# Layered trunk of windowed attention and rotary retention, with final RMS norm

A Trainium2 kernel in Tile, and a series of changes to it. Each change is traced through the code, then its result is given.

Each layer normalises 128-row pieces of the input, transposes them on TensorE into split fp16 `hT` tiles, and projects them in four groups per layer over 512-row blocks with `dense_T` and `dense_V`. Sliding-window attention with a relative bias, and a rotary retention with a running state, read those projections; `wout` projects the result back and adds the residual, and the last layer ends in an RMS norm. The code is woven from Python generators: `run` advances one dense block, calls `tick()` for work deferred by `later`, advances the previous block's attention by one step, and pulls background steps from the first-in-first-out list `bg`. Pools give each tag a fixed number of slots, for example three for `bias`, `wh` and `wl`, four for `w4`, five for `gt` and two for the PSUM tag `dense`. The semaphores come from the tracked accesses, and a tile's first write waits until its tag has a free slot.

## The inputs

The reference program's inputs, by name, type and shape:

~~~text
x: float32 [1, 2048, 1024]
positions: int32 [2048]
norm_gain: float32 [2, 1024]
w_in: float32 [2, 1024, 4096]
w_out: float32 [2, 1024, 1024]
rel_bias: float32 [2, 8, 513]
final_gain: float32 [1024]
~~~

## The kernel

This version passes the check below.

~~~python
from contextlib import ExitStack
import concourse.bass as bass
import concourse.tile as tile
from concourse import mybir
from concourse.masks import make_identity
from concourse._compat import with_exitstack
F16 = mybir.dt.float16
BF16 = mybir.dt.bfloat16
F32 = mybir.dt.float32
I32 = mybir.dt.int32
AF = mybir.ActivationFunctionType
ALU = mybir.AluOpType
AX = mybir.AxisListType
PSUM = bass.MemoryType.PSUM
DRAM = bass.MemoryType.DRAM
P = 128
EPS = 1e-6
HALF_PI = 1.5707963267948966
RELW = 767
NEG = -1e20
LN_PSC = 10 * 0.6931471805599453
@with_exitstack
def hybrid_trunk(ctx: ExitStack, tc: tile.TileContext, x, pos, gain, gcol, w_in, w_out, rel, fgain,
                 invf, dmask, dcol, out):
    nc = tc.nc
    SEQ, D = x.shape
    DEPTH = w_in.shape[0]
    KT = D // P
    NT = SEQ // P
    NS = SEQ // 512
    NSW = 4
    act, dve, pool, pe, sp = nc.scalar, nc.vector, nc.gpsimd, nc.tensor, nc.sync
    cp = ctx.enter_context(tc.tile_pool(name="cp", bufs=1))
    b1 = ctx.enter_context(tc.tile_pool(name="b1", bufs=1))
    b2 = ctx.enter_context(tc.tile_pool(name="b2", bufs=2))
    b3 = ctx.enter_context(tc.tile_pool(name="b3", bufs=3))
    hp = ctx.enter_context(tc.tile_pool(name="hp", bufs=NS))
    w4 = ctx.enter_context(tc.tile_pool(name="w4", bufs=4))
    gp = ctx.enter_context(tc.tile_pool(name="gp", bufs=5))
    dp = ctx.enter_context(tc.tile_pool(name="dp", bufs=1, space=DRAM))
    psD = ctx.enter_context(tc.tile_pool(name="psD", bufs=2, space=PSUM))
    psS = ctx.enter_context(tc.tile_pool(name="psS", bufs=1, space=PSUM))
    psR = ctx.enter_context(tc.tile_pool(name="psR", bufs=4, space=PSUM))
    warm = cp.tile([P, 1], F32, tag="warm", name="warm")
    pool.memset(warm, 0.0)
    act.activation(warm, warm, AF.Exp)
    ones = cp.tile([P, 1], BF16, tag="ones", name="ones")
    pool.memset(ones, 1.0)
    ident = cp.tile([P, P], F32, tag="ident", name="ident")
    make_identity(nc, ident)
    mhalf = cp.tile([P, 1], F32, tag="mhalf", name="mhalf")
    pool.memset(mhalf, -0.5)
    invf_sb = cp.tile([P, 1], F32, tag="invf", name="invf_sb")
    gsb = cp.tile([P, DEPTH * KT], F32, tag="gsb", name="gsb")
    dcs = cp.tile([P, 12], F32, tag="dcs", name="dcs")
    y_d = [dp.tile([P, D], F32, tag=f"y_d{t}", name=f"y_d{t}") for t in range(NT)]
    x_d = [dp.tile([P, D], F32, tag=f"x_d{t}", name=f"x_d{t}") for t in range(NT)]
    tab_d = [dp.tile([2, P, 512], F32, tag=f"tab{n}", name=f"tab{n}") for n in range(NS)]
    TWO_PI = 6.283185307179586
    P1 = TWO_PI * 4096.0
    PA, PB, PC, PD = 25600.0, 134.0, 1.921875, 84.0 / 16384.0
    PE_ = P1 - PA - PB - PC - PD
    QA = 6.28125
    QB = round((TWO_PI - QA) * 2.0 ** 21) / 2.0 ** 21
    QC = TWO_PI - QA - QB
    MAGIC = 12582912.0
    PI_CL = 3.14159250259399414
    def tables(ns, wks):
        for n, wk in zip(ns, wks):
            ang, k, r, k2 = (wk[:, i, :] for i in range(4))
            pi = k2.bitcast(I32)
            for hf in range(2):
                o = n * 512 + hf * 256
                sp.dma_start(pi[hf * 64:(hf + 1) * 64, :], pos[None, o:o + 256].to_broadcast([64, 256]))
            def mulsub(dst, kk, c):
                dve.scalar_tensor_tensor(out=dst, in0=kk, scalar=-c, in1=dst, op0=ALU.mult, op1=ALU.add)
            def rnd(dst, src, mul):
                dve.tensor_scalar(dst, src, mul, MAGIC, op0=ALU.mult, op1=ALU.add)
                dve.tensor_scalar(dst, dst, -MAGIC, None, op0=ALU.add)
            dve.tensor_copy(ang, pi)
            dve.tensor_scalar(ang, ang, invf_sb[:, 0:1], None, op0=ALU.mult)
            rnd(k, ang, 1.0 / P1)
            for c in (PA, PB, PC):
                mulsub(ang, k, c)
            yield
            dve.tensor_scalar(k2, k, -(PD + PE_), None, op0=ALU.mult)
            dve.tensor_tensor(k2, k2, ang, op=ALU.add)
            rnd(k2, k2, 1.0 / TWO_PI)
            mulsub(ang, k2, QA)
            mulsub(ang, k, PD)
            yield
            mulsub(ang, k2, QB)
            mulsub(ang, k, PE_)
            mulsub(ang, k2, QC)
            yield
            dve.tensor_scalar(ang, ang, PI_CL, -PI_CL, op0=ALU.min, op1=ALU.max)
            dve.tensor_scalar(k, ang, HALF_PI, -TWO_PI, op0=ALU.is_gt, op1=ALU.mult)
            dve.tensor_tensor(k, k, ang, op=ALU.add)
            dve.tensor_scalar(k, k, HALF_PI, PI_CL, op0=ALU.add, op1=ALU.min)
            yield
        for wk in wks:
            ang, k, r, k2 = (wk[:, i, :] for i in range(4))
            act.activation(r, ang, AF.Sin)
            act.activation(k2, k, AF.Sin)
            dve.tensor_scalar(ang, r, -1.0, None, op0=ALU.mult)
        yield
        for n, wk in zip(ns, wks):
            ang, k, r, k2 = (wk[:, i, :] for i in range(4))
            for hf in range(2):
                sl = slice(hf * 64, hf * 64 + 64)
                cs = slice(hf * 256, hf * 256 + 256)
                sp.dma_start(tab_d[n][0, 0:64, cs], k2[sl, :])
                sp.dma_start(tab_d[n][0, 64:128, cs], k2[sl, :])
                sp.dma_start(tab_d[n][1, 0:64, cs], ang[sl, :])
                sp.dma_start(tab_d[n][1, 64:128, cs], r[sl, :])
            tab_done.add(n)
            yield
    class St:
        pass
    def pow2_scale(mx, lo, nm):
        e = b2.tile([P, 1], I32, tag="p2e", name=f"e{nm}")
        s = b2.tile([P, 1], I32, tag="p2s", name=f"s{nm}", bufs=8)
        i = b2.tile([P, 1], I32, tag="p2i", name=f"i{nm}", bufs=24)
        dve.tensor_scalar(mx, mx, lo, None, op0=ALU.max)
        dve.tensor_scalar(e, mx.bitcast(I32), 0x7F800000, None, op0=ALU.bitwise_and)
        dve.tensor_scalar(i, e, float(14 << 23), None, op0=ALU.subtract)
        dve.tensor_scalar(s, e, -1.0, float(268 << 23), op0=ALU.mult, op1=ALU.add)
        return s.bitcast(F32), i.bitcast(F32)
    def norm_scale(sq, nm, ig=None, k=14):
        e = b2.tile([P, 1], I32, tag="p2e", name=f"e{nm}")
        s = b2.tile([P, 1], I32, tag="p2s", name=f"s{nm}", bufs=8)
        i = b2.tile([P, 1], I32, tag="p2i", name=f"i{nm}", bufs=24)
        dve.tensor_scalar(e, sq.bitcast(I32), 24, 23, op0=ALU.logical_shift_right, op1=ALU.logical_shift_left)
        dve.tensor_scalar(s, e, -1.0, float((190 + k) << 23), op0=ALU.mult, op1=ALU.add)
        dve.tensor_scalar(i, e, float((64 - k) << 23), None, op0=ALU.add)
        if ig is not None:
            dve.tensor_tensor(i.bitcast(F32), i.bitcast(F32), ig, op=ALU.mult)
        return s.bitcast(F32), i.bitcast(F32)
    gains = {}
    def gain_load(l):
        g = gains[l]
        g.b = cp.tile([P, D], F32, tag="gb", name=f"gb{l}")
        sp.dma_start(g.b, gain[l:l + 1, :].to_broadcast([P, D]))
    def gain_scale(l):
        g = gains[l] = St()
        m = b2.tile([P, KT], F32, tag="gsq", name=f"gsq{l}")
        ss = b2.tile([P, 1], F32, tag="gss", name=f"gss{l}")
        gk = gsb[:, l * KT:(l + 1) * KT]
        dve.tensor_tensor_reduce(out=m, in0=gk, in1=gk, scale=1.0, scalar=0.0, op0=ALU.mult, op1=ALU.add, accum_out=ss)
        s_, i_ = norm_scale(allsum(lowp(ss, f"g{l}"), f"g{l}", 2.0 ** -60), f"g{l}", None, -1)
        g.i = b2.tile([P, 1], F32, tag="gi", name=f"gi{l}")
        g.m = b2.tile([P, 1], F32, tag="gm", name=f"gm{l}")
        g.e = b2.tile([P, 1], F32, tag="ge", name=f"ge{l}")
        dve.tensor_copy(g.i, i_)
        dve.scalar_tensor_tensor(out=g.m, in0=g.i, scalar=2.0 ** -20 / D, in1=g.i, op0=ALU.mult, op1=ALU.mult)
        dve.scalar_tensor_tensor(out=g.e, in0=g.i, scalar=2.0 ** -20 * EPS, in1=g.i, op0=ALU.mult, op1=ALU.mult)
    def mul_cols(tag, a, b, c, nm, bufs=4):
        t_ = b2.tile([P, 1], F32, tag=tag, name=f"{tag}{nm}", bufs=bufs)
        pool.tensor_scalar(t_, a, c, None, op0=ALU.mult)
        if b is not None:
            pool.tensor_tensor(t_, t_, b, op=ALU.mult)
        return t_
    hT = {}
    ring = {}
    def rms(xt, m, e, nm, junk, on_dve=False):
        ss = b2.tile([P, 1], F32, tag="ss", name=f"ss{nm}")
        if on_dve:
            dve.tensor_tensor_reduce(out=junk, in0=xt, in1=xt, scale=1.0, scalar=0.0, op0=ALU.mult, op1=ALU.add,
                                     accum_out=ss)
        else:
            act.activation(junk, xt, AF.Square, accum_out=ss)
        dve.tensor_scalar(ss, ss, m, e, op0=ALU.mult, op1=ALU.add)
        rs = b2.tile([P, 1], F32, tag="rs", name=f"rs{nm}")
        pool.tensor_tensor(rs, ss, mhalf, op=ALU.pow)
        return rs
    def norm(l, t, xt, sq_dve=False, mul_dve=False):
        n, a = divmod(t, 4)
        if a == 0:
            hT[l, n] = (hp.tile([P, KT, 512], F16, tag="hTh", name=f"hTh{l}_{n}"),
                        hp.tile([P, KT, 512], F16, tag="hTl", name=f"hTl{l}_{n}"))
        hh, hl = (h_[:, :, a * P:(a + 1) * P] for h_ in hT[l, n])
        nm = f"n{l}_{t}"
        rs = rms(xt if sq_dve else xt.rearrange("p (k c) -> p k c", c=P), gains[l].m, gains[l].e, nm,
                 psS.tile([P, D], F32, tag="S", name=f"pj{nm}") if sq_dve else hh, sq_dve)
        yield
        if mul_dve:
            dve.scalar_tensor_tensor(out=xt, in0=xt, scalar=rs[:, 0:1], in1=gains[l].b, op0=ALU.mult, op1=ALU.mult)
        else:
            act.activation(xt, xt, AF.Copy, scale=rs[:, 0:1])
            yield
            pool.tensor_tensor(xt, xt, gains[l].b, op=ALU.mult)
        yield
        transpose_split(xt, hh, hl, nm)
        yield
    def transpose_split(src, dh, dl, nm):
        for h in range(2):
            k0, k1 = h * KT // 2, (h + 1) * KT // 2
            pt = psR.tile([P, KT // 2, P], F32, tag="small", name=f"pt{nm}_{h}")
            for kt in range(k0, k1):
                pe.transpose(pt[:, kt - k0, :], src[:, kt * P:(kt + 1) * P], ident)
            act.activation(dh[:, k0:k1, :], pt, AF.Copy)
            dve.tensor_tensor(dl[:, k0:k1, :], pt, dh[:, k0:k1, :], op=ALU.subtract)
    TSEC = (0, 1, 4, 5)
    VSEC = (2, 6, 3, 7)
    def load_sec(src, nm, halves=False):
        v = src.rearrange("(k p) c -> p k c", p=P)
        if not halves:
            st = w4.tile([P, KT, P], F32, tag="w4", name=f"st{nm}")
            sp.dma_start(st, v)
            return [(st, 0, KT)]
        h = KT // 2
        st = [b2.tile([P, h, P], F32, tag=("rot2", "rot3")[i], name=f"st{nm}_{i}") for i in range(2)]
        for i in range(2):
            sp.dma_start(st[i], v[:, i * h:(i + 1) * h, :])
        return [(st[i], i * h, (i + 1) * h) for i in range(2)]
    keep = tc.keep_in_program_order
    def sumsq(sts, nm, dst):
        m1 = b2.tile([P, len(sts)], F32, tag="m1", name=f"m1{nm}", bufs=4)
        for i, (st, k0, k1) in enumerate(sts):
            act.activation(st if dst is None else dst[:, k0:k1, :], st, AF.Square, accum_out=m1[:, i:i + 1])
        if len(sts) == 2:
            dve.tensor_tensor(m1[:, 0:1], m1[:, 0:1], m1[:, 1:2], op=ALU.add)
        return m1[:, 0:1]
    def lowp(m1, nm):
        mb = b2.tile([P, 1], BF16, tag="mb", name=f"mb{nm}", bufs=4)
        dve.tensor_copy(mb, m1)
        return mb
    def allsum(mb, nm, lo=2.0 ** -60):
        ps = psR.tile([P, 512], F32, tag="small", name=f"ms{nm}")
        pe.matmul(ps[:, 0:1], ones.to_broadcast([P, P]), mb, start=True, stop=True)
        m2 = b2.tile([P, 1], F32, tag="m2", name=f"m2{nm}")
        dve.tensor_scalar(m2, ps[:, 0:1], lo, None, op0=ALU.max)
        return m2
    def convert(sts, dh, dl, s_, on_pool=False):
        for (st, k0, k1) in sts:
            act.activation(dh[:, k0:k1, :], st, AF.Copy, scale=s_[:, 0:1])
        yield
        for (st, k0, k1) in sts:
            if on_pool:
                pool.tensor_scalar(st, st, s_[:, 0:1], None, op0=ALU.mult)
                pool.tensor_tensor(dl[:, k0:k1, :], st, dh[:, k0:k1, :], op=ALU.subtract)
            else:
                dve.scalar_tensor_tensor(out=dl[:, k0:k1, :], in0=st, scalar=s_[:, 0:1], in1=dh[:, k0:k1, :],
                                         op0=ALU.mult, op1=ALU.subtract)
        yield
    class Grp:
        tdone = 0
        vdone = 0
    class Sections:
        def __init__(self, l, s, g, halves=False):
            g.msk = b2.tile([P, P], F32, tag="msk", name=f"msk{l}_{s}")
            sp.dma_start(g.msk, dmask[:, s, :])
            self.l, self.s, self.g, self.halves = l, s, g, halves
            self.nm = f"T{l}_{s}"
            self.sts, self.sq, self.iv, self.sv = [], [None] * 4, [None] * 4, [None] * 4
            g.h = b3.tile([P, 4, KT, P], F16, tag="wh", name=f"wh{self.nm}")
            g.l = b3.tile([P, 4, KT, P], F16, tag="wl", name=f"wl{self.nm}")
        def load(self, j):
            o = TSEC[j] * 512 + self.s * P
            self.sts.append(load_sec(w_in[self.l, :, o:o + P], f"{self.nm}{j}", self.halves))
        def square(self, j):
            nm = f"{self.nm}{j}"
            self.sq[j] = lowp(sumsq(self.sts[j], nm, self.g.h[:, j]), nm)
        def scale(self, j):
            nm = f"{self.nm}{j}"
            self.sv[j], self.iv[j] = norm_scale(allsum(self.sq[j], nm), nm, gains[self.l].i)
        def split(self, j):
            g, iv, nm = self.g, self.iv, self.nm
            yield from convert(self.sts[j], g.h[:, j], g.l[:, j], self.sv[j], (self.l, self.s, j) == (0, 0, 3))
            g.tdone = j + 1
            if j == 1:
                g.c = mul_cols("c", iv[0], iv[1], 2.0 ** 9, nm)
                g.nc = mul_cols("nc", g.c, None, -1.0, nm)
                g.ci = b2.tile([P, 1], F32, tag="ci", name=f"ci{nm}", bufs=4)
                dve.reciprocal(g.ci, g.c)
            if j == 2:
                g.urq = mul_cols("urq", iv[2], None, 2.0 ** -10, nm)
            if j == 3:
                g.urk = mul_cols("urk", iv[3], None, 2.0 ** -10, nm)
    def prep_T(l, s, g, halves=False):
        w = Sections(l, s, g, halves)
        w.load(0)
        yield
        for j in range(4):
            if j < 3:
                w.load(j + 1)
            yield
            w.square(j)
            yield
            yield
            yield
            w.scale(j)
            yield from w.split(j)
    def prep_V(l, s, g):
        nm = f"V{l}_{s}"
        g.vh = b3.tile([P, KT, 512], F16, tag="wh", name=f"wh{nm}")
        g.vl = b3.tile([P, KT, 512], F16, tag="wl", name=f"wl{nm}")
        c0 = s * P
        sts = []
        def ld(j):
            o = VSEC[j] * 512 + c0
            sts.append(load_sec(w_in[l, :, o:o + P], f"{nm}{j}"))
        def cv(j, s_):
            return convert(sts[j], g.vh[:, :, j * P:(j + 1) * P], g.vl[:, :, j * P:(j + 1) * P], s_)
        ld(0)
        ld(1)
        yield
        iv = [None] * 3
        for j in range(2):
            yield
            m1 = lowp(sumsq(sts[j], f"{nm}{j}", g.vh[:, :, j * P:(j + 1) * P]), f"{nm}{j}")
            yield
            yield
            yield
            m = allsum(m1, f"{nm}{j}")
            sv, iv[j] = norm_scale(m, f"{nm}{j}", gains[l].i)
            yield from cv(j, sv)
            ld(2 + j)
        yield
        m2 = sumsq(sts[2], f"{nm}2", g.vh[:, :, 2 * P:3 * P])
        yield
        yield
        m3 = sumsq(sts[3], f"{nm}3", g.vh[:, :, 3 * P:4 * P])
        dve.tensor_tensor(m2, m2, m3, op=ALU.add)
        m2 = lowp(m2, f"{nm}2")
        yield
        yield
        yield
        m = allsum(m2, f"{nm}2")
        sv, iv[2] = norm_scale(m, f"{nm}2", gains[l].i)
        g.urv = mul_cols("urv", iv[1], None, 2.0 ** -10, nm)
        g.ugh = mul_cols("ugh", iv[2], None, 2.0 ** -11, nm)
        g.ka = mul_cols("ka", iv[0], iv[2], 2.0 ** -5, nm)
        gk = mul_cols("gqk", iv[2], dcs[:, 4 + s:5 + s], 2.0 ** -11, nm)
        dve.tensor_tensor(gk, gk, gk, op=ALU.mult)
        dve.reciprocal(gk, gk)
        g.ra = mul_cols("ra", gk, dcs[:, 8 + s:9 + s], 1.0, nm)
        g.re = mul_cols("re", gk, None, EPS, nm)
        yield from cv(2, sv)
        yield from cv(3, sv)
        g.vdone = 4
    def prep_Omax(l, go):
        nm = f"O{l}"
        mm = b2.tile([P, 1], F32, tag="omax", name=f"omax{nm}")
        st = load_sec(w_out[l, :, 0:P], f"{nm}m0")
        for j in range(KT):
            yield
            m1 = sumsq(st, f"{nm}m{j}", None)
            if j + 1 < KT:
                st = load_sec(w_out[l, :, (j + 1) * P:(j + 2) * P], f"{nm}m{j + 1}")
            if j == 0:
                dve.tensor_copy(mm, m1)
            else:
                dve.tensor_tensor(mm, mm, m1, op=ALU.add)
        mm = lowp(mm, nm)
        yield
        yield
        m = allsum(mm, nm)
        sv, iv = norm_scale(m, nm)
        go.os = b2.tile([P, 1], F32, tag="o_s", name=f"o_s{l}")
        go.oi = b2.tile([P, 1], F32, tag="o_i", name=f"o_i{l}")
        dve.tensor_copy(go.os, sv)
        dve.tensor_copy(go.oi, iv)
        yield
    def prep_O(l, c, g, go):
        nm = f"O{l}_{c}"
        g.vh = b3.tile([P, KT, 512], F16, tag="wh", name=f"wh{nm}")
        g.vl = b3.tile([P, KT, 512], F16, tag="wl", name=f"wl{nm}")
        sts = [load_sec(w_out[l, :, c * 512:c * 512 + P], f"{nm}0")]
        yield
        for j in range(4):
            if j < 3:
                o = c * 512 + (j + 1) * P
                sts.append(load_sec(w_out[l, :, o:o + P], f"{nm}{j + 1}"))
            yield from convert(sts[j], g.vh[:, :, j * P:(j + 1) * P], g.vl[:, :, j * P:(j + 1) * P], go.os)
    toep = {}
    NH = 4 * 2 * DEPTH
    rel_d = dp.tile([NH, RELW + 1], F32, tag="rel_d", name="rel_d")
    def rel_reverse():
        c8 = (RELW + 1) // P
        rl = w4.tile([P, D], F32, tag="w4", name="rl")
        rt = b1.tile([P, c8, NH], F32, tag="dT", name="rt")
        anti = b1.tile([P, P], F32, tag="ktok", name="anti")
        pool.memset(rl[0:NH, 0:RELW + 1], 0.0)
        pool.memset(anti, 0.0)
        pool.affine_select(out=anti, in_=anti, compare_op=ALU.not_equal, fill=1.0, base=1 - P, pattern=[[1, P]],
                           channel_multiplier=1)
        sp.dma_start(rl[0:NH, 0:RELW], rel)
        yield
        ps = psR.tile([P, c8, NH], F32, tag="small", name="rlt")
        for c in range(c8):
            pe.transpose(ps[:, c, :], rl[0:NH, c * P:(c + 1) * P], ident[0:NH, 0:NH])
        dve.tensor_copy(rt, ps)
        yield
        pr = psS.tile([P, 8, P], F32, tag="S", name="rlr")
        for c in range(c8):
            pe.matmul(pr[0:NH, c8 - 1 - c, :], rt[:, c, :], anti, start=True, stop=True)
        dve.tensor_copy(rl[0:NH, 0:RELW + 1], pr[0:NH, 0:c8, :].rearrange("p c i -> p (c i)"))
        sp.dma_start(rel_d, rl[0:NH, 0:RELW + 1])
        yield
    def bias_scratch(l, s):
        for hh in range(2):
            h = 2 * s + hh
            d = dp.tile([P * RELW], F32, tag=f"toep{l}_{h}", name=f"toep{l}_{h}")
            sp.dma_start(d.rearrange("(p w) -> p w", w=RELW),
                         rel_d[l * 8 + h:l * 8 + h + 1, 1:RELW + 1].to_broadcast([P, RELW]))
            toep[l, h] = d
        yield
    def bias_tiles(l, s, g):
        g.bias = []
        for hh in range(2):
            h = 2 * s + hh
            bt = b3.tile([P, 640], F32, tag="bias", name=f"bias{l}_{h}")
            sp.dma_start(bt, toep[l, h][127:127 + P * (RELW - 1)].rearrange("(p w) -> p w", w=RELW - 1)[:, 0:640])
            pool.memset(bt[64:128, 0:64], NEG)
            pool.memset(bt[0:64, 576:640], NEG)
            pool.tensor_scalar(bt, bt, g.ci[:, 0:1], None, op0=ALU.mult)
            g.bias.append(bt)
            yield
    pipe = []
    def flow(k=0):
        if len(pipe) > k:
            pipe.pop(0)()
    deferred = []
    def later(k, fn):
        deferred.append([k, fn])
    def tick():
        due = []
        for d in deferred:
            d[0] -= 1
            if d[0] <= 0:
                due.append(d)
        for d in due:
            deferred.remove(d)
            d[1]()
    def dense_T(l, s, n, g, st):
        hh, hl = hT[l, n]
        nm = f"{l}_{s}_{n}"
        st.tabc = b1.tile([P, 512], F32, tag="tabc", name=f"tabc{nm}")
        st.tabs = b1.tile([P, 512], F32, tag="tabs", name=f"tabs{nm}")
        def tab_load():
            while n not in tab_done:
                pull(1)
            sp.dma_start(st.tabc, tab_d[n][0])
            sp.dma_start(st.tabs, tab_d[n][1])
        def evacuate(j, ps):
            if j == 0:
                st.q = b2.tile([P, 2, 2, 512], F16, tag="q", name=f"q{nm}")
                qq = b1.tile([P, 2, 512], F16, tag="qq", name=f"qq{nm}")
                act.activation(qq[:, 0, :], ps, AF.Copy, scale=2.0 ** -16)
                dve.scalar_tensor_tensor(out=qq[:, 1, :], in0=ps, scalar=2.0 ** -16, in1=qq[:, 0, :], op0=ALU.mult,
                                         op1=ALU.subtract)
                for hx in range(2):
                    for half in range(2):
                        sp.dma_start(st.q[half * 64:half * 64 + 64, hx], qq[hx * 64:hx * 64 + 64])
            elif j == 1:
                st.k = b3.tile([P, 2, 512], F16, tag="k", name=f"k{nm}")
                kk = b1.tile([P, 2, 512], F16, tag="qq", name=f"kk{nm}")
                kh, kl = kk[:, 0, :], kk[:, 1, :]
                act.activation(kh, ps, AF.Copy, scale=2.0 ** -16)
                dve.scalar_tensor_tensor(out=kl, in0=ps, scalar=2.0 ** -16, in1=kh, op0=ALU.mult, op1=ALU.subtract)
                sp.dma_start(st.k[0:64, 0, :], kh[0:64, :])
                sp.dma_start(st.k[64:128, 1, :], kh[64:128, :])
                sp.dma_start(st.k[64:128, 0, :], kl[0:64, :])
                sp.dma_start(st.k[0:64, 1, :], kl[64:128, :])
            else:
                if j == 2 and first:
                    tab_load()
                u = g.urq if j == 2 else g.urk
                rot = b2.tile([P, 512], F32, tag=f"rot{j}", name=f"rot{nm}_{j}")
                act.activation(rot, ps, AF.Copy, scale=u[:, 0:1])
                def swap(rot=rot, j=j):
                    swp = b1.tile([P, 512], F32, tag="swp", name=f"swp{nm}_{j}")
                    sp.dma_start(swp[0:64, :], rot[64:128, :])
                    sp.dma_start(swp[64:128, :], rot[0:64, :])
                    def turn():
                        pool.tensor_tensor(rot, rot, st.tabc, op=ALU.mult)
                        pool.tensor_tensor(swp, swp, st.tabs, op=ALU.mult)
                        pool.tensor_tensor(rot, rot, swp, op=ALU.add)
                    later(3, turn)
                if j == 2:
                    st.rq = rot
                    swap()
                else:
                    st.rk = rot
                    later(2, swap)
        first = (l, s, n) == (0, 0, 0)
        if first:
            ps = [psD.tile([P, 512], F32, tag="dense", name=f"dT{nm}_{j}") for j in range(2)]
            for (j, a) in ((0, 0), (0, 1), (1, 0), (1, 1), (0, 2), (1, 2), (0, 3), (1, 3)):
                cs = slice(a * P, (a + 1) * P)
                m = 0
                for (w_, h_) in ((g.h, hh), (g.h, hl), (g.l, hh)):
                    for kt in range(KT):
                        pe.matmul(ps[j][:, cs], w_[:, j, kt, :], h_[:, kt, cs], start=(m == 0), stop=(m == 23))
                        m += 1
                if a == 3:
                    evacuate(j, ps[j])
                yield
        for j in range(2 if first else 0, 4):
            if j == 2 and not first:
                tab_load()
            ps = psD.tile([P, 512], F32, tag="dense", name=f"dT{nm}_{j}")
            while g.tdone <= j:
                pull(1)
            m = 0
            for kt in range(KT):
                for (w_, h_) in ((g.h, hh), (g.h, hl), (g.l, hh)):
                    pe.matmul(ps, w_[:, j, kt, :], h_[:, kt, :], start=(m == 0), stop=(m == 23))
                    m += 1
                    if m in (8, 16):
                        yield
            evacuate(j, ps)
            yield
    def dense_V(l, s, n, g, st):
        hh, hl = hT[l, n]
        nm = f"{l}_{s}_{n}"
        st.v = b3.tile([P, 4, 2, 129], F16, tag="v", name=f"v{nm}")
        pool.memset(st.v[:, :, :, 64:65], 1.0)
        st.rv, st.g = [], []
        while g.vdone < 4:
            pull(1)
        for a in range(4):
            ps = psD.tile([P, 512], F32, tag="dense", name=f"dV{nm}_{a}")
            m = 0
            for kt in range(KT):
                for (w_, h_) in ((g.vh, hh), (g.vl, hh), (g.vh, hl)):
                    pe.matmul(ps, h_[:, kt, a * P:(a + 1) * P], w_[:, kt, :], start=(m == 0), stop=(m == 23))
                    m += 1
                    if m in (8, 16):
                        yield
            rv = gp.tile([P, P], F32, tag="rv", name=f"rv{nm}_{a}")
            gt = gp.tile([P, 256], F32, tag="gt", name=f"gt{nm}_{a}")
            pv_ = ps[:, 0:P].rearrange("p (h d) -> p h d", h=2)
            vh_ = st.v[:, a, :, 0:64]
            act.activation(vh_, pv_, AF.Copy, scale=2.0 ** -16)
            act.activation(gt, ps[:, 256:512], AF.Tanh, scale=g.ugh[:, 0:1])
            act.activation(rv, ps[:, P:256], AF.Copy, scale=g.urv[:, 0:1])
            dve.scalar_tensor_tensor(out=st.v[:, a, :, 65:129], in0=pv_, scalar=2.0 ** -16, in1=vh_,
                                     op0=ALU.mult, op1=ALU.subtract)
            dve.scalar_tensor_tensor(out=gt, in0=gt, scalar=1.0, in1=ps[:, 256:512], op0=ALU.add, op1=ALU.mult)
            st.rv.append(rv)
            st.g.append(gt)
            yield
    def attention(l, s, n, g, st, prev):
        units = []
        for a in range(4):
            for hx in range(2):
                units.append((a, hx))
        ya = {}
        def qk(a, hx):
            u = St()
            u.a, u.hx = a, hx
            u.nm = f"{l}_{s}_{n}_{a}_{hx}"
            u.nb = nb = min(5, 4 * n + a + 1)
            u.w = w = nb * P
            u.kts = [(st if t // 4 == n else prev, t % 4) for t in range(4 * n + a + 1 - nb, 4 * n + a + 1)]
            S = psS.tile([P, 1024], F32, tag="S", name=f"S{u.nm}")
            cs = slice(a * P, (a + 1) * P)
            cuts = sorted({0, nb} | {j for j in range(nb) if u.kts[j] == (st, 0) or j == 4})
            for j0, j1 in zip(cuts, cuts[1:]):
                q_, a_ = u.kts[j0]
                k_ = q_.k[:, hx, a_ * P:(a_ + j1 - j0) * P]
                o = S[:, j0 * P:j1 * P]
                pe.matmul(o, st.q[:, hx, 0, cs], k_, start=True, stop=False)
                pe.matmul(o, st.q[:, hx, 1, cs], k_, start=False, stop=True)
            v = b2.tile([P, 640], F32, tag="sc", name=f"sc{u.nm}")[:, 0:w]
            m = b2.tile([P, 1], F32, tag="mq", name=f"mq{u.nm}")
            dve.tensor_tensor_reduce(out=v, in0=S[:, 0:w], in1=g.bias[hx][:, 640 - w:640], scale=1.0, scalar=-3.0e38,
                                     op0=ALU.add, op1=ALU.max, accum_out=m)
            dve.tensor_scalar(m, m, g.nc[:, 0:1], LN_PSC, op0=ALU.mult, op1=ALU.add)
            act.activation(v, v, AF.Exp, bias=m[:, 0:1], scale=g.c[:, 0:1])
            pq = b2.tile([P, 1280], F16, tag="pq", name=f"pq{u.nm}")
            act.activation(pq[:, 0:w], v, AF.Copy)
            pool.tensor_tensor(pq[:, w:2 * w], v, pq[:, 0:w], op=ALU.subtract)
            u.p = b2.tile([P, 10, P], F16, tag="pT", name=f"pT{u.nm}")[:, 0:2 * nb, :]
            later(1, lambda: sp.dma_start_transpose(out=u.p, in_=pq[:, 0:2 * w]))
            return u
        def pv(u):
            t = 4 * n + u.a
            o = psR.tile([P, 512], F32, tag="small", name=f"o{u.nm}")
            for b, (q_, a_) in enumerate(u.kts):
                v_ = q_.v[:, a_, u.hx, :]
                pe.matmul(o[:, 0:65], u.p[:, b, :], v_[:, 0:65], start=(b == 0), stop=False)
                pe.matmul(o[:, 0:64], u.p[:, b, :], v_[:, 65:129], start=False, stop=False)
                pe.matmul(o[:, 0:65], u.p[:, u.nb + b, :], v_[:, 0:65], start=False, stop=(b == u.nb - 1))
            def out_():
                rl = b2.tile([P, 1], F32, tag="rl", name=f"rl{u.nm}")
                dve.reciprocal(rl, o[:, 64:65])
                dve.tensor_tensor(rl, rl, g.ka, op=ALU.mult)
                if u.hx == 0:
                    ya[u.a] = b2.tile([P, P], F32, tag="ya", name=f"ya{u.nm}")
                y = ya[u.a]
                vs = slice(u.hx * 64, u.hx * 64 + 64)
                dve.scalar_tensor_tensor(out=y[:, vs], in0=o[:, 0:64], scalar=rl[:, 0:1], in1=st.g[u.a][:, vs],
                                         op0=ALU.mult, op1=ALU.mult)
                if u.hx == 1:
                    sp.dma_start(y_d[t][:, s * P:(s + 1) * P], y)
            later(1, out_)
        ret = retention(l, s, n, g, st)
        for i, (a, hx) in enumerate(units):
            u = qk(a, hx)
            yield
            flow(1)
            if i % 2 == 1:
                next(ret, None)
            yield
            if i % 2 == 0:
                next(ret, None)
            pipe.append(lambda u=u: pv(u))
            yield
    def retention(l, s, n, g, st):
        for a in range(4):
            t = 4 * n + a
            nm = f"{l}_{s}_{t}"
            cs = slice(a * P, (a + 1) * P)
            last = t == NT - 1
            r1 = psR.tile([P, 512], F32, tag="small", name=f"r1{nm}")
            pe.matmul(r1[:, 0:P], st.rk[:, cs], st.rq[:, cs], start=True, stop=True)
            dT = b1.tile([P, P], F32, tag="dT", name=f"dT{nm}")
            if not last:
                pe.transpose(r1[:, P:2 * P], st.rk[:, cs], ident)
                kt_ = b1.tile([P, P], F32, tag="ktok", name=f"ktok{nm}")
                act.activation(kt_, r1[:, P:2 * P], AF.Copy, scale=dcs[:, s:s + 1])
            dve.tensor_tensor(dT, r1[:, 0:P], g.msk, op=ALU.mult)
            yield
            r2 = psR.tile([P, 512], F32, tag="small", name=f"r2{nm}")
            pe.matmul(r2[:, 0:P], dT, st.rv[a], start=True, stop=(t == 0))
            if t > 0:
                pe.matmul(r2[:, 0:P], st.rq[:, cs], ring["state"], start=False, stop=True)
            if not last:
                pe.matmul(r2[:, P:2 * P], kt_, st.rv[a], start=True, stop=True)
                ns = b2.tile([P, P], F32, tag="state", name=f"state{nm}")
                if t > 0:
                    dve.scalar_tensor_tensor(out=ns, in0=ring["state"], scalar=(1.0 - 2.0 ** (-5 - s)) ** P,
                                             in1=r2[:, P:2 * P], op0=ALU.mult, op1=ALU.add)
                else:
                    dve.tensor_copy(ns, r2[:, P:2 * P])
                ring["state"] = ns
            ss = b2.tile([P, 1], F32, tag="rss", name=f"rss{nm}")
            act.activation(r2[:, 2 * P:3 * P], r2[:, 0:P], AF.Square, accum_out=ss)
            dve.tensor_scalar(ss, ss, g.ra[:, 0:1], g.re[:, 0:1], op0=ALU.mult, op1=ALU.add)
            pool.tensor_tensor(ss, ss, mhalf, op=ALU.pow)
            def fin(t=t, a=a, r2=r2, ss=ss, nm=nm):
                y = b1.tile([P, P], F32, tag="yr", name=f"yr{nm}")
                dve.scalar_tensor_tensor(out=y, in0=r2[:, 0:P], scalar=ss[:, 0:1], in1=st.g[a][:, P:256],
                                         op0=ALU.mult, op1=ALU.mult)
                sp.dma_start(y_d[t][:, 512 + s * P:512 + (s + 1) * P], y)
            later(2, fin)
            yield
    def y_load(l, t):
        u = St()
        u.nm = f"y{l}_{t}"
        u.t = t
        u.y = w4.tile([P, D], F32, tag="w4", name=f"yy{u.nm}")
        sp.dma_start(u.y, y_d[t])
        return u
    def x_load(l, u):
        u.x = w4.tile([P, D], F32, tag="w4", name=f"xx{u.nm}")
        sp.dma_start(u.x, x[u.t * P:(u.t + 1) * P, :] if l == 0 else x_d[u.t])
    def y_scale(l, u, go):
        m = b2.tile([P, 1], F32, tag="ym", name=f"ym{u.nm}")
        if u.t < 6 or l + 1 == DEPTH:
            junk = b1.tile([P, D], F16, tag=("qq", "tabc")[u.t % 2], name=f"yj{u.nm}")
            act.activation(junk, u.y, AF.Square, accum_out=m)
            dve.tensor_scalar(m, m, 2.0 ** -100, None, op0=ALU.max)
            sy, iy = norm_scale(m, u.nm)
        else:
            dve.tensor_reduce(m, u.y, axis=AX.X, op=ALU.max, apply_absolute_value=True)
            sy, iy = pow2_scale(m, 2.0 ** -80, u.nm)
        act.activation(u.y, u.y, AF.Copy, scale=sy[:, 0:1])
        u.sc = b2.tile([P, 1], F32, tag="osc", name=f"osc{u.nm}", bufs=4)
        dve.tensor_tensor(u.sc, iy, go.oi, op=ALU.mult)
    def y_split(u):
        u.h = b1.tile([P, KT, P], F16, tag=("qq", "tabc")[u.t % 2], name=f"yh{u.nm}")
        u.lo = b1.tile([P, KT, P], F16, tag=("swp", "tabs")[u.t % 2], name=f"yl{u.nm}")
        transpose_split(u.y, u.h, u.lo, u.nm)
    def final(t, xt):
        junk = psS.tile([P, D], F32, tag="S", name=f"fj{t}")
        rs = rms(xt, 1.0 / D, EPS, f"f{t}", junk)
        yield
        yield
        keep(dve.scalar_tensor_tensor(out=xt, in0=xt, scalar=rs[:, 0:1], in1=ring["fg"], op0=ALU.mult, op1=ALU.mult))
        sp.dma_start(out[t * P:(t + 1) * P, :], xt)
        yield
        yield
    def final_half(t, xt, c):
        lo, hi = xt[:, 0:512], xt[:, 512:1024]
        junk = psS.tile([P, D], F32, tag="S", name=f"fj{t}_{c}")
        ss = b2.tile([P, 1], F32, tag="ss", name=f"ssf{t}_{c}")
        act.activation(junk[:, 0:512], (lo, hi)[c], AF.Square, accum_out=ss)
        if c == 0:
            dve.tensor_scalar(ss, ss, 1.0 / D, EPS, op0=ALU.mult, op1=ALU.add)
            ring["fss"] = ss
            pool.tensor_tensor(lo, lo, ring["fg"][:, 0:512], op=ALU.mult)
            return
        dve.scalar_tensor_tensor(out=ss, in0=ss, scalar=1.0 / D, in1=ring["fss"], op0=ALU.mult, op1=ALU.add)
        rs = b2.tile([P, 1], F32, tag="rs", name=f"rsf{t}")
        pool.tensor_tensor(rs, ss, mhalf, op=ALU.pow)
        dve.scalar_tensor_tensor(out=hi, in0=hi, scalar=rs[:, 0:1], in1=ring["fg"][:, 512:1024], op0=ALU.mult,
                                 op1=ALU.mult)
        act.activation(lo, lo, AF.Copy, scale=rs[:, 0:1])
        sp.dma_start(out[t * P:(t + 1) * P, :], xt)
    def wout_first(l, go, us):
        us.append(y_load(l, 0))
        x_load(l, us[0])
        us.append(y_load(l, 1))
        for _ in range(3):
            yield
        y_scale(l, us[0], go)
        yield
        yield
        y_split(us[0])
        y_scale(l, us[1], go)
        yield
    def wout(l, go, gc, us):
        pnorm = None
        for t in range(NT):
            u = us[t]
            for i in range(6):
                c = i // 3
                if ring["att_done"] and i % 3 == 1:
                    flow()
                if i in (1, 2, 3, 5) and pnorm is not None:
                    next(pnorm, None)
                if i == 1 and t + 1 < NT:
                    x_load(l, us[t + 1])
                if i == 3 and t + 1 < NT:
                    y_split(us[t + 1])
                    if t + 2 < NT:
                        us.append(y_load(l, t + 2))
                if i == 5 and t + 2 < NT:
                    y_scale(l, us[t + 2], go)
                if i % 3 == 0:
                    ps = psD.tile([P, 512], F32, tag="dense", name=f"dO{l}_{t}_{c}")
                for m in range(8 * (i % 3), 8 * (i % 3) + 8):
                    kt, w = divmod(m, 3)
                    h_, w_ = ((u.h, gc[c].vh), (u.h, gc[c].vl), (u.lo, gc[c].vh))[w]
                    pe.matmul(ps, h_[:, kt, :], w_[:, kt, :], start=(m == 0), stop=(m == 23))
                if i % 3 == 2:
                    xs = u.x[:, c * 512:(c + 1) * 512]
                    keep(dve.scalar_tensor_tensor(out=xs, in0=ps, scalar=u.sc[:, 0:1], in1=xs, op0=ALU.mult, op1=ALU.add))
                    if l + 1 == DEPTH and t + 1 == NT:
                        final_half(t, u.x, c)
                if i < 5:
                    yield
            if l + 1 < DEPTH:
                sp.dma_start(x_d[t], u.x)
                pnorm = norm(l + 1, t, u.x, False, t >= NT - 2)
            else:
                pnorm = final(t, u.x) if t + 1 < NT else None
            yield
        if pnorm is not None:
            for _ in pnorm:
                pass
        yield
    bg = []
    tab_done = set()
    def push(gen, steps):
        bg.append([gen, steps])
    def pull(k):
        for _ in range(k):
            while bg:
                try:
                    next(bg[0][0])
                    bg[0][1] -= 1
                    break
                except StopIteration:
                    bg.pop(0)
    def drain(gen):
        for _ in gen:
            pass
    groups = {}
    def grp(l, s):
        if (l, s) not in groups:
            groups[l, s] = Grp()
        return groups[l, s]
    def run(gen, att, thirds):
        left = thirds
        for _ in gen:
            tick()
            if att[0] is not None and next(att[0], att) is att:
                att[0] = None
            ring["att_done"] = att[0] is None
            todo = sum(max(b[1], 0) for b in bg)
            if todo == 0 and bg:
                todo = 1
            if bg:
                pull(min(-(-todo // max(left, 1)), todo))
            left -= 1
    def norms_from_input(ts):
        xt = {}
        def ld(t):
            if t in ts:
                xt[t] = w4.tile([P, D], F32, tag="w4", name=f"xin{t}")
                sp.dma_start(xt[t], x[t * P:(t + 1) * P, :])
        ld(ts[0])
        yield
        for t in ts:
            ld(t + 1)
            yield
            yield from norm(0, t, xt[t], False, True)
    xa = b3.tile([P, 2, D], F32, tag="wh", name="xa")
    xb = b3.tile([P, 2, D], F32, tag="wl", name="xb")
    xs0 = [xa[:, 0, :], xa[:, 1, :], xb[:, 0, :], xb[:, 1, :]]
    states = {}
    st0 = states[0, 0, 0] = St()
    g00 = grp(0, 0)
    W = Sections(0, 0, g00)
    def x_in(t):
        sp.dma_start(xs0[t], x[t * P:(t + 1) * P, :])
    def go_on(*gens):
        for g_ in gens:
            next(g_, None)
    x_in(0)
    sp.dma_start(gsb, gcol)
    W.load(0)
    gain_scale(0)
    gain_load(0)
    x_in(1)
    W.load(1)
    x_in(2)
    x_in(3)
    W.load(2)
    W.load(3)
    sp.dma_start(invf_sb, invf)
    sp.dma_start(dcs, dcol)
    nx = [norm(0, t, xs0[t], t == 2, True) for t in range(4)]
    hv = [W.split(j) for j in range(4)]
    go_on(nx[0])
    W.square(0)
    go_on(nx[0])
    W.scale(0)
    go_on(hv[0], nx[0], nx[1], hv[0])
    d0 = dense_T(0, 0, 0, g00, st0)
    go_on(d0, nx[1])
    W.square(1)
    go_on(nx[2])
    W.scale(1)
    go_on(nx[1], d0, nx[3], hv[1], nx[2], hv[1], hv[1])
    t0 = tables([0], [xs0[0].rearrange("p (k c) -> p k c", c=256)])
    W.square(2)
    go_on(d0, d0, nx[2], nx[3])
    W.scale(2)
    go_on(d0, d0, hv[2], hv[2], nx[3], hv[2])
    W.square(3)
    go_on(d0, d0)
    W.scale(3)
    go_on(hv[3], hv[3], hv[3])
    for l in range(1, DEPTH):
        gain_scale(l)
    push(t0, 6)
    push(rel_reverse(), 3)
    push(prep_V(0, 0, g00), 23)
    push(bias_scratch(0, 0), 1)
    push(bias_tiles(0, 0, g00), 2)
    att = [None]
    for l in range(DEPTH):
        gO = [Grp(), Grp()]
        go = Grp()
        for s in range(NSW):
            g = grp(l, s)
            for n in range(NS):
                first = (l, s, n) == (0, 0, 0)
                if not first:
                    st = St()
                    states[l, s, n] = st
                    dT = dense_T(l, s, n, g, st)
                else:
                    st, dT = st0, d0
                if n == 0 and not first:
                    push(bias_scratch(l, s), 1)
                    push(bias_tiles(l, s, g), 2)
                if (l, s) == (0, 0):
                    if n > 0:
                        push(tables([n], [xs0[n].rearrange("p (k c) -> p k c", c=256)]), 6)
                    if n + 1 < NS:
                        push(norms_from_input(range(4 * n + 4, 4 * n + 8)), 21)
                if n == min(1, NS - 1):
                    if s + 1 < NSW:
                        push(prep_T(l, s + 1, grp(l, s + 1)), 25)
                    else:
                        push(prep_O(l, 0, gO[0], go), 9)
                if n == NS - 1 and s == 1 and l + 1 < DEPTH:
                    gain_load(l + 1)
                if n == min(2, NS - 1) and s == 0:
                    push(prep_Omax(l, go), 11)
                run(dT, att, 13 if first else 15 if n == 0 else 16 if (l, s) == (0, 0) else 24)
                if n == NS - 1:
                    if s + 1 < NSW:
                        push(prep_V(l, s + 1, grp(l, s + 1)), 23)
                    else:
                        push(prep_O(l, 1, gO[1], go), 9)
                if n == NS - 1 and s == NSW - 1:
                    us = []
                    push(wout_first(l, go, us), 6)
                run(dense_V(l, s, n, g, st), att, 24 if n == NS - 1 and s < NSW - 1 else 12)
                if att[0] is not None:
                    drain(att[0])
                att = [attention(l, s, n, g, st, states.get((l, s, n - 1)))]
        pull(1000)
        if l + 1 == DEPTH:
            ring["fg"] = b3.tile([P, D], F32, tag="wh", name="fg")
            sp.dma_start(ring["fg"], fgain.to_broadcast([P, D]))
        wo = wout(l, go, gO, us)
        run((next(wo) for _ in range(30)), att, 30)
        if l + 1 < DEPTH:
            push(prep_T(l + 1, 0, grp(l + 1, 0), True), 21)
        run((next(wo) for _ in range(6 * NT - 30 - 6)), att, 6 * NT - 30 - 6)
        pull(1000)
        if l + 1 < DEPTH:
            pV = prep_V(l + 1, 0, grp(l + 1, 0))
            next(pV)
            push(pV, 22)
        run(wo, att, 15)
def _consts():
    import numpy as np
    i64 = np.arange(64, dtype=np.float32)
    lin = i64 * np.float32(1.0 / 63.0)
    lin[-1] = 1.0
    inv = np.float32(1.0) / (10000.0 ** lin.astype(np.float64)).astype(np.float32)
    invf = np.concatenate([inv, inv]).astype(np.float32)[:, None]
    g = 1.0 - 2.0 ** (-5.0 - np.arange(4, dtype=np.float64))
    sc = 128.0 ** -0.5
    j = np.arange(128)[:, None]
    i = np.arange(128)[None, :]
    dmask = np.zeros((128, 4, 128))
    dcol = np.zeros((128, 12))
    p = np.arange(128)
    for h in range(4):
        m = g[h] ** (np.abs(i - j) - (i + 1.0)) * sc
        dmask[:, h] = np.where(j // 64 <= i // 64, m, 0.0)
        dcol[:, h] = g[h] ** (127.0 - p) * sc
        dcol[:, 4 + h] = g[h] ** (p + 1.0)
        dcol[:, 8 + h] = g[h] ** (2.0 * (p + 1.0)) / 128.0
    return invf, dmask.astype(np.float32), dcol.astype(np.float32)
def arrays_of(inputs):
    import numpy as np
    x = np.ascontiguousarray(inputs["x"])
    a = {"x": x[0], "pos": np.ascontiguousarray(inputs["positions"])}
    a["gain"] = np.ascontiguousarray(inputs["norm_gain"])
    dep, d = a["gain"].shape
    a["gcol"] = np.ascontiguousarray(a["gain"].reshape(dep, d // 128, 128).transpose(2, 0, 1).reshape(128, -1))
    a["w_in"] = np.ascontiguousarray(inputs["w_in"])
    a["w_out"] = np.ascontiguousarray(inputs["w_out"])
    rb = np.asarray(inputs["rel_bias"]).reshape(dep * 8, 513)
    a["rel"] = np.ascontiguousarray(np.concatenate([rb[:, 129:], np.repeat(rb[:, 512:], 383, axis=1)], axis=1))
    a["fgain"] = np.ascontiguousarray(inputs["final_gain"]).reshape(1, -1)
    a["invf"], a["dmask"], a["dcol"] = _consts()
    return a
def kernel(**inputs):
    import numpy as _np
    import concourse.bacc as _bacc
    import concourse.tile as _tile
    from concourse import mybir as _mybir
    from concourse.bass_utils import run_bass_kernel_spmd as _run
    nc = _bacc.Bacc("TRN2", target_bir_lowering=False, num_devices=1)
    arrays, args = {}, []
    for name, a in arrays_of(inputs).items():
        arrays[f"in_{name}_dram"] = a
        args.append(nc.dram_tensor(f"in_{name}_dram", a.shape, _mybir.dt.from_np(a.dtype), kind="ExternalInput").ap())
    shape = arrays["in_x_dram"].shape
    args.append(nc.dram_tensor("out_0_dram", shape, _mybir.dt.from_np(_np.dtype("float32")), kind="ExternalOutput").ap())
    with _tile.TileContext(nc) as tc:
        hybrid_trunk(tc, *args)
    r = _run(nc, [arrays], core_ids=[0])
    return r.results[0]["out_0_dram"][None]
~~~

## The check

Each version is built for the chip and then run in the instruction-level simulator with its race detector on. The run must end, and the outputs must be finite and agree with the reference within bounds. A version can fail by a data race (a PSUM bank conflict among them), a semaphore race, a deadlock, NaN or inf, wrong values, a read of memory that it has not written, or a refusal by the build. The simulator fills memory that was never written with NaN and refuses most reads of bytes that still belong to an earlier tile. Tile gives a tile its slot at its first write; tiles of one tag take their slots in the order in which the code first writes them, while other ready work may be reordered; a deadlock over slots is found when the kernel is built.

## Change 1, to the kernel above

~~~diff
--- before.py
+++ after.py
@@ -30,6 +30,8 @@
     NS = SEQ // 512
     NSW = 4
     act, dve, pool, pe, sp = nc.scalar, nc.vector, nc.gpsimd, nc.tensor, nc.sync
+    E = mybir.EngineType
+    ctx.enter_context(tc.manual_schedule(engines={E.PE, E.Activation, E.DVE, E.Pool, E.SP}))
     cp = ctx.enter_context(tc.tile_pool(name="cp", bufs=1))
     b1 = ctx.enter_context(tc.tile_pool(name="b1", bufs=1))
     b2 = ctx.enter_context(tc.tile_pool(name="b2", bufs=2))
@@ -213,7 +215,7 @@
         for i in range(2):
             sp.dma_start(st[i], v[:, i * h:(i + 1) * h, :])
         return [(st[i], i * h, (i + 1) * h) for i in range(2)]
-    keep = tc.keep_in_program_order
+    keep = lambda i: i
     def sumsq(sts, nm, dst):
         m1 = b2.tile([P, len(sts)], F32, tag="m1", name=f"m1{nm}", bufs=4)
         for i, (st, k0, k1) in enumerate(sts):
@@ -599,9 +601,9 @@
             later(1, out_)
         ret = retention(l, s, n, g, st)
         for i, (a, hx) in enumerate(units):
+            flow(1)
             u = qk(a, hx)
             yield
-            flow(1)
             if i % 2 == 1:
                 next(ret, None)
             yield
@@ -869,13 +871,17 @@
                 else:
                     st, dT = st0, d0
                 if n == 0 and not first:
-                    push(bias_scratch(l, s), 1)
-                    push(bias_tiles(l, s, g), 2)
+                    bs, bt = bias_scratch(l, s), bias_tiles(l, s, g)
+                    later(1, lambda bs=bs: next(bs))
+                    later(5, lambda bt=bt: next(bt))
+                    later(21, lambda bt=bt: next(bt))
                 if (l, s) == (0, 0):
-                    if n > 0:
-                        push(tables([n], [xs0[n].rearrange("p (k c) -> p k c", c=256)]), 6)
                     if n + 1 < NS:
                         push(norms_from_input(range(4 * n + 4, 4 * n + 8)), 21)
+                    if n + 1 < min(NS, 3):
+                        push(tables([n + 1], [xs0[n + 1].rearrange("p (k c) -> p k c", c=256)]), 6)
+                    if n == 1 and NS > 3:
+                        push(tables([3], [xs0[3].rearrange("p (k c) -> p k c", c=256)]), 6)
                 if n == min(1, NS - 1):
                     if s + 1 < NSW:
                         push(prep_T(l, s + 1, grp(l, s + 1)), 25)
~~~

The change puts all five engines under `tc.manual_schedule`, makes `keep` an identity, calls `flow(1)` before `qk`, issues `bias_scratch` and `bias_tiles` through `later`, and queues `tables` earlier. Two things are to be checked: whether the second `bias` tile's first write follows the earlier group's last `qk` read of the slot it takes, and whether all `tables` reads of `xa` and `xb` precede `prep_T`'s writes into their slots.

Tag `bias` has three slots and each group writes two tiles. `later(21, ...)` is registered at `n == 0`; `dense_T` gives 12 ticks and `dense_V` 12 more, so the second tile is issued at tick 21, before the new group's attention starts. The earlier group's last attention takes one step per tick and three per unit. Unit 6, `(3, 0)`, calls `qk` at step 19, the last read of that group's `bias[0]`. The slot is freed by an instruction already issued.

`pull` advances only `bg[0]`. `t0` is queued first, `tables` for block 1 at n = 0, and those for blocks 2 and 3 at n = 1, ahead of `prep_T`. All accesses through `xs0` therefore precede the first `g.h` and `g.l` writes of `prep_T(0, 1)`, which take the slots of `xa` and `xb`.

The five `gt` slots hold too. With `flow(1)` ahead of `qk`, `pv` of unit 5 is called at step 22 and its `out_` at tick 23. `dense_V` evacuates a = 3 on its 12th advance, the block's 24th, after that read of the old `gt`.

Verdict: it passes the check.

Result: the version passed the check.

## Change 2, on top of change 1

~~~diff
--- before.py
+++ after.py
@@ -466,8 +466,6 @@
                 sp.dma_start(st.k[64:128, 0, :], kl[0:64, :])
                 sp.dma_start(st.k[0:64, 1, :], kl[64:128, :])
             else:
-                if j == 2 and first:
-                    tab_load()
                 u = g.urq if j == 2 else g.urk
                 rot = b2.tile([P, 512], F32, tag=f"rot{j}", name=f"rot{nm}_{j}")
                 act.activation(rot, ps, AF.Copy, scale=u[:, 0:1])
@@ -476,16 +474,18 @@
                     sp.dma_start(swp[0:64, :], rot[64:128, :])
                     sp.dma_start(swp[64:128, :], rot[0:64, :])
                     def turn():
+                        if j == 2 and first:
+                            tab_load()
                         pool.tensor_tensor(rot, rot, st.tabc, op=ALU.mult)
                         pool.tensor_tensor(swp, swp, st.tabs, op=ALU.mult)
                         pool.tensor_tensor(rot, rot, swp, op=ALU.add)
-                    later(3, turn)
+                    later(13 if j == 2 and first else 3, turn)
                 if j == 2:
                     st.rq = rot
                     swap()
                 else:
                     st.rk = rot
-                    later(2, swap)
+                    later(11 if first else 2, swap)
         first = (l, s, n) == (0, 0, 0)
         if first:
             ps = [psD.tile([P, 512], F32, tag="dense", name=f"dT{nm}_{j}") for j in range(2)]
@@ -851,11 +851,7 @@
     go_on(hv[3], hv[3], hv[3])
     for l in range(1, DEPTH):
         gain_scale(l)
-    push(t0, 6)
-    push(rel_reverse(), 3)
     push(prep_V(0, 0, g00), 23)
-    push(bias_scratch(0, 0), 1)
-    push(bias_tiles(0, 0, g00), 2)
     att = [None]
     for l in range(DEPTH):
         gO = [Grp(), Grp()]
@@ -876,13 +872,14 @@
                     later(5, lambda bt=bt: next(bt))
                     later(21, lambda bt=bt: next(bt))
                 if (l, s) == (0, 0):
-                    if n + 1 < NS:
+                    if n == 1:
+                        push(tables([1], [xs0[1].rearrange("p (k c) -> p k c", c=256)]), 6)
+                    if 0 < n and n + 1 < NS:
                         push(norms_from_input(range(4 * n + 4, 4 * n + 8)), 21)
-                    if n + 1 < min(NS, 3):
-                        push(tables([n + 1], [xs0[n + 1].rearrange("p (k c) -> p k c", c=256)]), 6)
-                    if n == 1 and NS > 3:
-                        push(tables([3], [xs0[3].rearrange("p (k c) -> p k c", c=256)]), 6)
-                if n == min(1, NS - 1):
+                    if n == 1:
+                        for i in range(2, NS):
+                            push(tables([i], [xs0[i].rearrange("p (k c) -> p k c", c=256)]), 6)
+                if n == min(2 if (l, s) == (0, 0) else 1, NS - 1):
                     if s + 1 < NSW:
                         push(prep_T(l, s + 1, grp(l, s + 1)), 25)
                     else:
@@ -892,6 +889,12 @@
                 if n == min(2, NS - 1) and s == 0:
                     push(prep_Omax(l, go), 11)
                 run(dT, att, 13 if first else 15 if n == 0 else 16 if (l, s) == (0, 0) else 24)
+                if first:
+                    push(rel_reverse(), 3)
+                    push(bias_scratch(0, 0), 1)
+                    push(t0, 6)
+                    push(bias_tiles(0, 0, g00), 2)
+                    push(norms_from_input(range(4, 8)), 21)
                 if n == NS - 1:
                     if s + 1 < NSW:
                         push(prep_V(l, s + 1, grp(l, s + 1)), 23)
~~~

The change delays the first block's `swap`, `turn` and `tab_load`, and queues `t0`, `rel_reverse`, the first bias work, `norms_from_input`, later `tables` and `prep_T` at other points. Two things are to be checked: whether both delayed `turn` calls are issued before `retention` reads `st.rq` and `st.rk`, and whether `hT[0, 1]` is fully written in program order before `dense_T` for `n == 1` reads it.

`d0` has six yields left when `run` takes it, so `evacuate` falls in the advance just before tick 3 for j = 2 and just before tick 6 for j = 3. The first `swap` runs at once and its `turn`, counting 13, fires at tick 15. The second `swap`, counting 11, fires at tick 16, and its `turn` three ticks later, at tick 19. Ticks 7 to 18 belong to `dense_V`. Tick 19 opens the next `run`, where `tick()` precedes the attention step, and `retention` first reads `st.rk` and `st.rq` at step 3. Both turns come first. The single `swp` slot agrees: tick 15 reads it and tick 16 writes the next tile.

`norms_from_input(range(4, 8))` has 17 yields against 21 declared steps. It is pushed before the first `dense_V`, whose 12 ticks run `left` from 12 down to 1, and `pull(min(-(-todo // max(left, 1)), todo))` uses up every declared step by the last. The four `transpose_split` calls that fill `hT[0, 1]` are thus issued before `dense_T` for `n == 1` begins.

Verdict: it passes the check.

Result: the version passed the check.

## Change 3, on top of change 1

~~~diff
--- before.py
+++ after.py
@@ -30,8 +30,6 @@
     NS = SEQ // 512
     NSW = 4
     act, dve, pool, pe, sp = nc.scalar, nc.vector, nc.gpsimd, nc.tensor, nc.sync
-    E = mybir.EngineType
-    ctx.enter_context(tc.manual_schedule(engines={E.PE, E.Activation, E.DVE, E.Pool, E.SP}))
     cp = ctx.enter_context(tc.tile_pool(name="cp", bufs=1))
     b1 = ctx.enter_context(tc.tile_pool(name="b1", bufs=1))
     b2 = ctx.enter_context(tc.tile_pool(name="b2", bufs=2))
~~~

The change removes `tc.manual_schedule`, returning instruction order to the scheduler, while `keep` stays an identity and the rearranged calls remain. Two things are to be checked: whether the `w4` and `dense` slots in `wout` and `final` can always be released without `keep` on the `scalar_tensor_tensor` calls, and whether first writes to `bias`, `wh` and `wl` can always obtain slots when other ready work is reordered.

At `i == 1` of row block t, `w4` holds x of t-1, x of t and y of t+1; y of t was last read by `y_split` one block earlier. `x_load` takes the fourth slot. At `i == 3`, `y_split(us[t + 1])` stands before `y_load(l, t + 2)`. x of t-1 is last read by `i == 3` in `final` or `i == 5` in `norm`, before the next `x_load`. For `dense`, the `scalar_tensor_tensor` that reads `ps` stands before the next block's first matmul. Each slot is freed by work earlier in the code, and first writes of a tag keep code order, so no later tile takes it.

The second `bias` tile comes at tick 21, after unit 6's `qk` at step 19. `prep_T(0, 1)` is queued behind every `tables`, and `prep_V` behind its predecessor's last `dense_T`. Of the `wh` tiles, only that of `prep_V(l + 1, 0)` is first written ahead, in the code, of the last read of the tile whose slot it takes, `gO[0].vh`. The last block's c = 0 matmuls need `u.h`, `u.lo` and a `dense` slot, nothing from `prep_V`, so they finish and free it.

Verdict: it passes the check.

Result: the version passed the check.

## Change 4, to the kernel above

~~~diff
--- before.py
+++ after.py
@@ -30,6 +30,8 @@
     NS = SEQ // 512
     NSW = 4
     act, dve, pool, pe, sp = nc.scalar, nc.vector, nc.gpsimd, nc.tensor, nc.sync
+    E = mybir.EngineType
+    ctx.enter_context(tc.manual_schedule(engines={E.PE, E.Activation, E.DVE, E.Pool, E.SP}))
     cp = ctx.enter_context(tc.tile_pool(name="cp", bufs=1))
     b1 = ctx.enter_context(tc.tile_pool(name="b1", bufs=1))
     b2 = ctx.enter_context(tc.tile_pool(name="b2", bufs=2))
@@ -213,7 +215,7 @@
         for i in range(2):
             sp.dma_start(st[i], v[:, i * h:(i + 1) * h, :])
         return [(st[i], i * h, (i + 1) * h) for i in range(2)]
-    keep = tc.keep_in_program_order
+    keep = lambda i: i
     def sumsq(sts, nm, dst):
         m1 = b2.tile([P, len(sts)], F32, tag="m1", name=f"m1{nm}", bufs=4)
         for i, (st, k0, k1) in enumerate(sts):
~~~

The change puts all five engines under `tc.manual_schedule` and makes `keep` an identity, leaving every call where it was. Two things are to be checked: whether each new group's `bias_tiles` writes come, in program order, after the `qk` reads that free their `bias` slots, and whether `prep_T(0, 1)` first writes its `wh` and `wl` tiles after the last `tables` access to `xa` and `xb`.

Tag `bias` has three slots and each group writes two tiles. `bias_tiles` for group (0, 1) is pushed behind `prep_V`; its second tile is issued two ticks into `dense_V`, after attention step 14, while unit 6's `qk`, the last reader of the earlier `bias[0]`, comes at step 19. That is a fault, but it lies in block (0, 1, 0).

The other place comes earlier, in block (0, 0, 1). `bg` is first in, first out, and n = 1 pushes `tables` for `xs0[1]`, the norms, then `prep_T`. `tables` for `xs0[2]` and `xs0[3]`, the halves of `xb`, are pushed only at n = 2 and 3. The three `wl` slots hold `xb` and group (0, 0)'s `g.l` and `g.vl`.

`prep_T(0, 1)` reaches `dve.scalar_tensor_tensor(out=dl[:, k0:k1, :]`, which needs a fourth, and VectorE, held to program order, stops. `xb` awaits `tables` instructions behind it on VectorE. `g.l` and `g.vl` await block 3's matmuls, whose `hT[0, 3]` VectorE also writes behind it. No slot can free.

Verdict: it deadlocks.

Result: the version deadlocked.

~~~text
DeadlockException: Deadlock detected!
Tile wlT0_1_1287 (needed by I-1346, InstTensorScalarPtr from kernel.py::245) is waiting for a slot of tag 'wl' of pool 'b3' (bufs=3); all of that tag's slots are held by wlT0_0_146, wlV0_0_658, xb_142.
If the tiles on a line above must be live at the same time, raise bufs= for their tag or give some of them another tag.
  line 966, in kernel: with _tile.TileContext(nc) as tc:
~~~
